# A change to a kernel

A Trainium2 kernel in Tile. Each change is traced through the code before it is run; then its result is given, and at the end why.

## The inputs

From the reference program:

~~~python
D_MODEL = 1024
BATCH = 1
SEQ = 512
DEPTH = 2
D_MIX = D_MODEL
N_MIXERS = 4
D_GROUP = D_MIX // N_MIXERS
HEAD_DIM = 64
N_HEADS = D_GROUP // HEAD_DIM
CONF_KERNEL = 31
SHORT_KERNEL = 3
POOL_WINDOWS = (2, 4, 8, 16)
POOL_GROUP = D_GROUP // len(POOL_WINDOWS)
CHUNK = 128
D_FF = 2816
N_IN_PIECES = 8
D_IN = N_IN_PIECES * D_GROUP
FFN_RESIDUAL = 0.5
EPS = 1e-6
kernel_name = "hybrid_macaron_parallel_conv_pool_gmlp"
_first_inputs = setup_inputs
_narrow_inputs = setup_inputs
~~~

The reference program's inputs, by name, type and shape:

~~~text
x: float32 [1, 512, 1024]
ffn1_norm: float32 [2, 1024]
ffn1_w1: float32 [2, 1024, 2816]
ffn1_w3: float32 [2, 1024, 2816]
ffn1_w2: float32 [2, 2816, 1024]
mix_norm: float32 [2, 1024]
w_in: float32 [2, 1024, 2048]
conf_conv_w: float32 [2, 31, 256]
conf_conv_b: float32 [2, 256]
conf_ln_g: float32 [2, 256]
conf_ln_b: float32 [2, 256]
sconv_w: float32 [2, 3, 256]
pool_w: float32 [2, 4, 64, 64]
pool_scale: float32 [2, 256]
gmlp_ln_g: float32 [2, 256]
gmlp_ln_b: float32 [2, 256]
gmlp_w_s: float32 [2, 4, 128, 128]
gmlp_b_s: float32 [2, 4, 128]
w_out: float32 [2, 1024, 1024]
ffn2_norm: float32 [2, 1024]
ffn2_w1: float32 [2, 1024, 2816]
ffn2_w3: float32 [2, 1024, 2816]
ffn2_w2: float32 [2, 2816, 1024]
final_norm: float32 [1024]
~~~

## The kernel

This version passes the check below.

~~~python
from contextlib import ExitStack
import numpy as np
import concourse.bass as bass
import concourse.tile as tile
from concourse import mybir
from concourse._compat import with_exitstack
from concourse.masks import make_identity
F32 = mybir.dt.float32
F32R = mybir.dt.float32r
AF = mybir.ActivationFunctionType
ALU = mybir.AluOpType
P = 128
T = 512
D = 1024
KD = D // P
DFF = 2816
KF = DFF // P
KH = KF // 2
DEPTH = 2
EPS = 1e-6
TAPS = 31
NB = T // P
WARM = 40
SUB = [(0, 2), (2, 2), (4, 2), (6, 2), (8, 2), (10, 1)]
MIX_ORDER = (4, 5, 2, 3, 6, 7)
C_CW = 0
C_CB = C_CW + 2 * TAPS
C_CG = C_CB + 2
C_CBB = C_CG + 2
C_SW = C_CBB + 2
C_PS = C_SW + 6
C_LAYER = C_PS + 2
C_IW = DEPTH * C_LAYER
C_R16 = C_IW + 2
C_ALL = C_R16 + 32
@with_exitstack
def trunk(ctx: ExitStack, tc: tile.TileContext, x, par, gains, tab, w13, w2, wi, wg, wo, out):
    nc = tc.nc
    V, S, G, PE = nc.vector, nc.scalar, nc.gpsimd, nc.tensor
    const = ctx.enter_context(tc.tile_pool(name="const", bufs=1))
    acts = ctx.enter_context(tc.tile_pool(name="acts", bufs=1))
    wts = ctx.enter_context(tc.tile_pool(name="wts", bufs=4))
    tmp = ctx.enter_context(tc.tile_pool(name="tmp", bufs=2))
    small = ctx.enter_context(tc.tile_pool(name="small", bufs=2))
    psm = ctx.enter_context(tc.tile_pool(name="psm", bufs=8, space=bass.MemoryType.PSUM))
    mean_w = const.tile([P, P], F32, name="mean_w")
    V.memset(mean_w, 1.0 / 256.0)
    ones = const.tile([P, 4], F32, name="ones")
    V.memset(ones, 1.0)
    expo = const.tile([P, 4], F32, name="expo")
    V.memset(expo, -0.5)
    warm = const.tile([P, 4], F32, name="warm")
    S.activation(warm, ones, AF.Silu)
    xt = [acts.tile([P, D], F32, name=f"x{b}", tag=f"x{b}") for b in range(NB)]
    def load_gain(i):
        g = tmp.tile([P, D], F32, tag="gain", name=f"gain{i}", bufs=1)
        nc.sync.dma_start(g, gains[i])
        return g
    for b in (2, 3):
        nc.sync.dma_start(xt[b], x[b])
    first_gain = load_gain(0)
    ident = const.tile([P, P], F32, name="ident")
    make_identity(nc, ident)
    def bank(name, shape=(P, T)):
        return psm.tile(list(shape), F32, tag="ps", name=name)
    def load(src, shape, name):
        raw = wts.tile(list(shape), F32, tag="raw", name=f"raw_{name}", bufs=4)
        nc.sync.dma_start(raw, src)
        return raw
    def split_w(raw, shape, name, pool=None, tags=("whi", "wlo")):
        pool = pool or wts
        hi = pool.tile(list(shape), F32R, tag=tags[0], name=f"whi_{name}")
        S.copy(hi, raw)
        lo = pool.tile(list(shape), F32R, tag=tags[1], name=f"wlo_{name}")
        V.tensor_tensor(lo, raw, hi.bitcast(F32), ALU.subtract)
        return hi, lo
    def load_w(src, ncol, name):
        return split_w(load(src, (P, ncol), name), (P, ncol), name)
    def mm3(ps, sh, sl, mh, ml, first, last, more=False):
        PE.matmul(ps, sh, mh, start=first, stop=False, skip_group_check=more)
        PE.matmul(ps, sh, ml, start=False, stop=False, skip_group_check=more)
        PE.matmul(ps, sl, mh, start=False, stop=last, skip_group_check=more)
    def rsqrt(v, n, name):
        y = small.tile([P, n], F32, tag=f"ry{n}", name=f"ry_{name}")
        G.tensor_tensor(y, v, expo[:, 0:n], ALU.pow)
        return y
    class Norm:
        def __init__(self, name, index):
            self.name, self.index = name, index
            self.ss, self.xn = {}, {}
            self.gain = None
            self.hi = self.lo = None
        def square(self, b, c):
            with tc.high_priority(offset=400):
                if b not in self.ss:
                    self.ss[b] = small.tile([P, 2], F32, tag="ss", name=f"ss_{self.name}{b}", bufs=4)
                sq = tmp.tile([P, T], F32, tag="sq", name=f"sq_{self.name}{b}{c}", bufs=1)
                S.activation(
                    sq, xt[b][:, c * T : (c + 1) * T], AF.Square, scale=1.0 / 32.0,
                    accum_out=self.ss[b][:, c : c + 1],
                )
        def scale(self, b):
            with tc.high_priority(offset=400):
                if self.gain is None:
                    self.gain = first_gain if self.index == 0 else load_gain(self.index)
                v = small.tile([P, 1], F32, tag="nv", name=f"nv_{self.name}{b}", bufs=4)
                ss = self.ss[b]
                V.tensor_scalar(v, ss[:, 0:1], ss[:, 1:2], EPS, ALU.add, ALU.add)
                y = rsqrt(v, 1, f"{self.name}{b}")
                xn = tmp.tile([P, D], F32, tag="xn", name=f"xn_{self.name}{b}")
                V.scalar_tensor_tensor(xn, xt[b], y, self.gain, ALU.mult, ALU.mult)
                self.xn[b] = xn
        def turn(self, b):
            with tc.high_priority(offset=400):
                if self.hi is None:
                    self.hi = [acts.tile([P, 4, T], F32R, tag=f"gh{q}", name=f"gh{q}_{self.name}") for q in range(2)]
                    self.lo = [acts.tile([P, 4, T], F32R, tag=f"gl{q}", name=f"gl{q}_{self.name}") for q in range(2)]
                s = slice(b * P, (b + 1) * P)
                for q in range(2):
                    ps = bank(f"pt_{self.name}{b}{q}", (P, 4, P))
                    for k in range(4):
                        c = (4 * q + k) * P
                        PE.transpose(ps[:, k], self.xn[b][:, c : c + P], ident)
                    S.copy(self.hi[q][:, :, s], ps)
                    V.tensor_tensor(self.lo[q][:, :, s], ps, self.hi[q][:, :, s].bitcast(F32), ALU.subtract)
        def h(self, k):
            return self.hi[k // 4][:, k % 4]
        def l(self, k):
            return self.lo[k // 4][:, k % 4]
        def last(self, b):
            self.scale(b)
            nc.sync.dma_start(out[b], self.xn[b])
    HALF = (slice(0, 256), slice(256, 512))
    def up(f, nrm, turns, name):
        a = [
            [acts.tile([P, n, T], F32, tag=f"a{h}{j}", name=f"a{h}{j}_{name}") for j, (_, n) in enumerate(SUB)]
            for h in range(2)
        ]
        s1, s2 = [], []
        def sums(j):
            n = SUB[j][1]
            a11, a21 = a[0][j][:, :, HALF[0]], a[0][j][:, :, HALF[1]]
            a22 = a[1][j][:, :, HALF[1]]
            t1 = acts.tile([P, n, 256], F32, tag=f"S{j}", name=f"s1_{name}{j}")
            V.tensor_tensor(t1, a21, a22, ALU.subtract)
            t2 = acts.tile([P, n, 256], F32, tag=f"U{j}", name=f"s2_{name}{j}")
            V.tensor_tensor(t2, t1, a11, ALU.subtract)
            V.tensor_tensor(a21, a11, a21, ALU.subtract)
            s1.append(t1)
            s2.append(t2)
        def out_of(p1, p3, h, j, i, k):
            sg = tmp.tile([P, T], F32, tag="sg", name=f"sg_{name}{k}", bufs=2)
            S.activation(sg, p1, AF.Silu)
            V.tensor_tensor(a[h][j][:, i], p3, sg, ALU.mult)
        order = [(h, j, i) for j, (_, n) in enumerate(SUB) for h in range(2) for i in range(n)]
        heads = []
        for h, j, i in order[:2]:
            k = h * KH + SUB[j][0] + i
            ps = [bank(f"p{e}_{name}{k}") for e in (1, 3)]
            w = [load_w(w13[f, k, e], D, f"{name}{'ab'[e]}{k}") for e in range(2)]
            heads.append((h, j, i, k, ps, w))
        for r in (1, 0):
            for _, _, _, _, ps, w in heads:
                for e in range(2):
                    for k in range(KD):
                        c = slice(k * P, (k + 1) * P)
                        mm3(
                            ps[e][:, HALF[r]], w[e][0][:, c], w[e][1][:, c],
                            nrm.h(k)[:, HALF[r]], nrm.l(k)[:, HALF[r]], k == 0, k == KD - 1,
                        )
            if r == 1:
                turns()
        for h, j, i, k, ps, _ in heads:
            out_of(ps[0], ps[1], h, j, i, k)
        for h, j, i in order[2:]:
            kf = h * KH + SUB[j][0] + i
            ps = []
            for e in range(2):
                w = load_w(w13[f, kf, e], D, f"{name}{'ab'[e]}{kf}")
                p = bank(f"p{2 * e + 1}_{name}{kf}")
                for k in range(KD):
                    c = slice(k * P, (k + 1) * P)
                    mm3(p, w[0][:, c], w[1][:, c], nrm.h(k), nrm.l(k), k == 0, k == KD - 1)
                ps.append(p)
            out_of(ps[0], ps[1], h, j, i, kf)
            if h == 1 and i == SUB[j][1] - 1:
                sums(j)
        return a, s1, s2
    def down(f, a, s1, s2, nxt, name, end=False):
        tt = [acts.tile([P, 4, T], F32, tag=("gh0", "gh1", "gl0")[q], name=f"tt{q}_{name}") for q in range(3)]
        def tview(j):
            n = SUB[j][1]
            return tt[j // 2][:, (j % 2) * 2 : (j % 2) * 2 + n]
        def piece(r, c, j, m):
            k, n = SUB[j]
            return load(w2[f, r, c, :, k : k + n], (P, n, T), f"{name}{m}{j}")
        def wsplit(raw, j, m):
            return split_w(raw, (P, SUB[j][1], T), f"{name}{m}{j}")
        def asplit(src, j, m):
            n = SUB[j][1]
            hi = acts.tile([P, n, 256], F32R, tag="ah", name=f"ah_{name}{m}{j}", bufs=6)
            S.copy(hi, src)
            lo = acts.tile([P, n, 256], F32R, tag="al", name=f"al_{name}{m}{j}", bufs=6)
            V.tensor_tensor(lo, src, hi.bitcast(F32), ALU.subtract)
            return hi, lo
        def product(banks, j, av, wv, more=False, tiles=(0, 1)):
            n = SUB[j][1]
            for t in tiles:
                ts = slice(t * P, (t + 1) * P)
                for i in range(n):
                    mm3(
                        banks[t], av[0][:, i, ts], av[1][:, i, ts], wv[0][:, i], wv[1][:, i],
                        not more and j == 0 and i == 0, j == len(SUB) - 1 and i == n - 1, more,
                    )
        def add(r, c, t, ps, sign):
            b = 2 * r + t
            xs = xt[b][:, c * T : (c + 1) * T]
            with tc.high_priority(offset=400):
                V.scalar_tensor_tensor(xs, ps, 0.5 * sign, xs, ALU.mult, ALU.add)
        def quarter(r, h, j):
            return a[h][j][:, :, HALF[r]]
        J = range(len(SUB))
        Z = [bank(f"pz{t}_{name}") for t in range(2)]
        X = [bank(f"px{t}_{name}") for t in range(2)]
        for j in J:
            b11 = piece(0, 0, j, "a")
            av, wv = asplit(quarter(0, 0, j), j, "a"), wsplit(b11, j, "a")
            product(X, j, av, wv)
            b12 = piece(0, 1, j, "b")
            V.tensor_tensor(tview(j), b11, b12, ALU.add)
            av, wv = asplit(s1[j], j, "b"), wsplit(tview(j), j, "b")
            product(Z, j, av, wv)
        for t in range(2):
            add(0, 0, t, X[t], 1)
            add(1, 1, t, Z[t], 1)
        Q = [bank(f"pq{t}_{name}") for t in range(2)]
        for j in J:
            b12, b22 = piece(0, 1, j, "c"), piece(1, 1, j, "d")
            V.tensor_tensor(b12, b12, b22, ALU.add)
            av, wv = asplit(quarter(1, 0, j), j, "c"), wsplit(b12, j, "c")
            product(Q, j, av, wv)
            V.tensor_tensor(tview(j), tview(j), b22, ALU.add)
            av, wv = asplit(s2[j], j, "d"), wsplit(tview(j), j, "d")
            product(X, j, av, wv, True)
        for t in range(2):
            add(1, 1, t, Q[t], -1)
            add(0, 1, t, X[t], -1)
            add(1, 0, t, X[t], 1)
            add(1, 1, t, X[t], -1)
            nxt.square(2 + t, 1)
        W = [bank(f"pw{t}_{name}") for t in range(2)]
        for j in J:
            b21 = piece(1, 0, j, "e")
            av, wv = asplit(quarter(0, 1, j), j, "e"), wsplit(b21, j, "e")
            V.tensor_tensor(s2[j], s2[j], quarter(0, 1, j), ALU.add)
            product(W, j, av, wv)
            V.tensor_tensor(tview(j), tview(j), b21, ALU.add)
            av, wv = asplit(quarter(1, 1, j), j, "f"), wsplit(tview(j), j, "f")
            product(Q, j, av, wv, True)
        for t in range(2):
            add(1, 0, t, Q[t], 1)
            nxt.square(2 + t, 0)
            if end:
                nxt.last(2 + t)
            else:
                nxt.scale(2 + t)
        for t in range(2):
            add(0, 0, t, W[t], 1)
            nxt.square(t, 0)
        held = []
        for j in J:
            b22 = piece(1, 1, j, "g")
            av, wv = asplit(s2[j], j, "g"), wsplit(b22, j, "g")
            if j < 4:
                product(Z, j, av, wv, True)
            else:
                held.append((j, av, wv))
            if j == 3 and not end:
                for t in range(2):
                    nxt.turn(2 + t)
        for t in range(2):
            for j, av, wv in held:
                product(Z, j, av, wv, True, (t,))
            add(0, 1, t, Z[t], 1)
            nxt.square(t, 1)
            if end:
                nxt.last(t)
            else:
                nxt.scale(t)
    def ffn(f, nrm, nxt, name, turns, end=False):
        down(f, *up(f, nrm, turns, name), nxt, name, end)
    class Scratch:
        def __init__(self, nm):
            self.nm = nm
            self.f32 = [f"S{j}" for j in range(5)] + [f"U{j}" for j in range(5)] + ["ah"] * 6 + ["al"] * 6
            self.pairs = {F32: ["a13", "a14"], F32R: [f"a0{j}" for j in range(5)] + [f"a1{j}" for j in range(3)]}
            self.half = {F32: None, F32R: None}
        def __call__(self, name, dt=F32, shape=(P, T)):
            if dt == F32 and self.f32:
                tag = self.f32.pop(0)
                return acts.tile(list(shape), F32, tag=tag, name=name, bufs=6 if tag in ("ah", "al") else 1)
            if self.half[dt] is None:
                pair = acts.tile([P, 2, T], dt, tag=self.pairs[dt].pop(0), name=f"pair_{name}")
                self.half[dt] = pair[:, 1]
                flat = pair[:, 0]
            else:
                flat = self.half[dt]
                self.half[dt] = None
            if len(shape) == 3:
                flat = flat.rearrange("p (a b) -> p a b", a=shape[1])
            return flat
    def mixers(l, nrm, nxt, turns):
        base = l * C_LAYER
        nm = f"L{l}"
        scratch = Scratch(nm)
        def col(c):
            return pt[:, c : c + 1]
        tg, tw, tp = (scratch(f"tab{i}_{nm}") for i in range(3))
        ws = scratch(f"ws_{nm}", shape=(P, 4, P))
        for i, t in enumerate((tg, tw, tp)):
            nc.sync.dma_start(t, tab[l, i])
        G.affine_select(
            ws, tw.rearrange("p (h t) -> p h t", t=P),
            pattern=[[0, 4], [1, P]], compare_op=ALU.is_ge, fill=0.0, base=0, channel_multiplier=-1,
        )
        def proj_w(mt):
            return load_w(wi[l, mt], D, f"{nm}i{mt}")
        def proj_mm(p, w, c=slice(0, T)):
            for k in range(KD):
                ks = slice(k * P, (k + 1) * P)
                mm3(p[:, c], w[0][:, ks], w[1][:, ks], nrm.h(k)[:, c], nrm.l(k)[:, c], k == 0, k == KD - 1)
        def proj(mt):
            w = proj_w(mt)
            p = bank(f"pi_{nm}{mt}")
            proj_mm(p, w)
            return p
        wgt = load_w(wg[l, :, 0:D], D, f"{nm}g0"), load_w(wg[l, :, D : 2 * D], D, f"{nm}g1")
        vn = [None, None]
        def values(bp):
            pv = bank(f"pgv_{nm}{bp}", (P, 2, 256))
            for bb in range(2):
                b = 2 * bp + bb
                bs = slice(b * P, (b + 1) * P)
                for k in range(KD):
                    w = wgt[k // 4]
                    c = slice((k % 4) * 256, (k % 4 + 1) * 256)
                    mm3(pv[:, bb, :], nrm.h(k)[:, bs], nrm.l(k)[:, bs], w[0][:, c], w[1][:, c], k == 0, k == KD - 1)
            vt = scratch(f"gv_{nm}{bp}", shape=(P, 2, 256))
            st = small.tile([P, 2, 6], F32, tag="bst", name=f"bst_{nm}{bp}")
            mv = small.tile([P, 2, 2], F32, tag="bmv", name=f"bmv_{nm}{bp}")
            var = small.tile([P, 2], F32, tag="bva", name=f"bva_{nm}{bp}")
            for bb in range(2):
                V.bn_stats(st[:, bb], pv[:, bb])
                V.bn_aggr(mv[:, bb], st[:, bb])
            V.tensor_scalar_add(var, mv[:, :, 1], EPS)
            rs = rsqrt(var, 2, f"gl_{nm}{bp}")
            V.scalar_tensor_tensor(var, mv[:, :, 0], -1.0, rs, ALU.mult, ALU.mult)
            for bb in range(2):
                S.activation(
                    vt[:, bb], pv[:, bb], AF.Identity, bias=var[:, bb : bb + 1], scale=rs[:, bb : bb + 1]
                )
            V.tensor_tensor(vt, vt, tg[:, None, 0:256].broadcast_to([P, 2, 256]), ALU.mult)
            V.tensor_tensor(vt, vt, tg[:, None, 256:512].broadcast_to([P, 2, 256]), ALU.add)
            vn[bp] = vt
        ya = []
        def gated(j, pg, pv):
            g = scratch(f"cg_{nm}{j}")
            S.activation(g, pg, AF.Sigmoid)
            v = scratch(f"cv_{nm}{j}")
            V.tensor_tensor(v, pv, g, ALU.mult)
            ya.append((v, g))
        values(1)
        wgate, wval = proj_w(2), proj_w(0)
        pg, pv = bank(f"pi_{nm}2"), bank(f"pi_{nm}0")
        proj_mm(pg, wgate, HALF[1])
        proj_mm(pv, wval, HALF[1])
        turns()
        proj_mm(pg, wgate, HALF[0])
        proj_mm(pv, wval, HALF[0])
        gated(0, pg, pv)
        pg = proj(3)
        gated(1, pg, proj(1))
        values(0)
        mix = {}
        def pool(j):
            pp = proj(10 + j)
            xp = scratch(f"px_{nm}{j}")
            S.copy(xp, pp)
            bufs = [scratch(f"pw_{nm}{j}{i}") for i in range(2)]
            cur = xp
            for i, w in enumerate((1, 2) if j == 0 else (1, 2, 4, 8)):
                nx = bufs[i % 2]
                if i < (1 if j == 0 else 3):
                    S.copy(nx[:, 0:w], cur[:, 0:w])
                    V.tensor_tensor(nx[:, w:], cur[:, w:], cur[:, : T - w], ALU.add)
                else:
                    S.copy(nx[0:64], cur[0:64])
                    S.copy(nx[64:P, 0:w], cur[64:P, 0:w])
                    V.tensor_tensor(nx[64:P, w:], cur[64:P, w:], cur[64:P, : T - w], ALU.add)
                cur = nx
            d = bufs[0]
            n = slice(0, 16)
            V.tensor_tensor(d[:, n], cur[:, n], pt[:, C_R16 + 16 * j : C_R16 + 16 * j + 16], ALU.mult)
            V.tensor_tensor(d[:, n], d[:, n], xp[:, n], ALU.subtract)
            V.scalar_tensor_tensor(d[:, 16:], cur[:, 16:], col(C_IW + j), xp[:, 16:], ALU.mult, ALU.subtract)
            return d
        def pooled(j, d):
            py = bank(f"py_{nm}{j}")
            PE.matmul(py, tp[:, 256 + j * P : 256 + (j + 1) * P], d, start=True, stop=True)
            hi = scratch(f"yc_{nm}{j}h", F32R)
            S.activation(hi, py, AF.Copy, scale=col(base + C_PS + j))
            lo = scratch(f"yc_{nm}{j}l", F32R)
            V.scalar_tensor_tensor(lo, py, col(base + C_PS + j), hi.bitcast(F32), ALU.mult, ALU.subtract)
            mix[4 + j] = hi, lo
        def split2(t, name):
            hi = scratch(f"{name}h", F32R)
            S.copy(hi, t)
            lo = scratch(f"{name}l", F32R)
            V.tensor_tensor(lo, t, hi.bitcast(F32), ALU.subtract)
            return hi, lo
        def sconv(j, between):
            pc = proj(6 + j)
            c = scratch(f"sc_{nm}{j}")
            S.copy(c, pc)
            px = proj(8 + j)
            between()
            V.tensor_tensor(c, px, c, ALU.mult)
            acc = scratch(f"sa_{nm}{j}")
            for kk in range(3):
                cw = col(base + C_SW + j * 3 + 2 - kk)
                if kk == 0:
                    S.activation(acc, c, AF.Copy, scale=cw)
                else:
                    V.scalar_tensor_tensor(
                        acc[:, kk:], c[:, : T - kk], cw, acc[:, kk:], ALU.mult, ALU.add
                    )
            pb = proj(4 + j)
            V.tensor_tensor(acc, pb, acc, ALU.mult)
            mix[2 + j] = split2(acc, f"yb_{nm}{j}")
        def gating(j):
            pu = proj(12 + j)
            u = scratch(f"gu_{nm}{j}")
            S.copy(u, pu)
            pm = bank(f"pm_{nm}{j}")
            for b in range(NB):
                for hh in range(2):
                    h = 2 * j + hh
                    PE.matmul(
                        pm[hh * 64 : (hh + 1) * 64, b * P : (b + 1) * P],
                        vn[b // 2][:, b % 2, h * 64 : (h + 1) * 64],
                        ws[:, h, :],
                        start=True, stop=True,
                    )
            y = scratch(f"yd_{nm}{j}")
            V.tensor_tensor(
                y.rearrange("p (n t) -> p n t", t=P), pm.rearrange("p (n t) -> p n t", t=P),
                tp[:, None, j * P : (j + 1) * P].broadcast_to([P, NB, P]), ALU.add,
            )
            V.tensor_tensor(y, y, u, ALU.mult)
            mix[6 + j] = split2(y, f"yd_{nm}{j}")
        ds = [pool(j) for j in range(2)]
        for j in range(2):
            sconv(j, lambda: pooled(j, ds[j]))
        for j in range(2):
            gating(j)
        wr, pw = {}, {}
        def fetch(c):
            for i in range(3):
                src = wo[l, c, :, 2 * i : 2 * i + 2]
                raw = load(src, (P, 2, T), f"{nm}o{c}{i}")
                wr[c, i] = split_w(raw, (P, 2, T), f"{nm}o{c}{i}")
        def part(b, c):
            pw[b, c] = bank(f"po_{nm}{b}{c}")
            bs = slice(b * P, (b + 1) * P)
            for i in range(3):
                for e in range(2):
                    hi, lo = mix[MIX_ORDER[2 * i + e]]
                    mm3(
                        pw[b, c], hi[:, bs], lo[:, bs], wr[c, i][0][:, e], wr[c, i][1][:, e],
                        i == 0 and e == 0, False,
                    )
        fetch(0)
        for kk in range(TAPS):
            for j in range(2):
                v, acc = ya[j]
                cw = col(base + C_CW + j * TAPS + TAPS - 1 - kk)
                if kk == 0:
                    S.activation(acc, v, AF.Identity, bias=col(base + C_CB + j), scale=cw)
                else:
                    V.scalar_tensor_tensor(acc[:, kk:], v[:, : T - kk], cw, acc[:, kk:], ALU.mult, ALU.add)
        part(2, 0)
        part(3, 0)
        pmn = bank(f"pmn_{nm}")
        for j in range(2):
            PE.matmul(pmn, mean_w, ya[j][1], start=(j == 0), stop=(j == 1))
        part(0, 0)
        part(1, 0)
        for j in range(2):
            V.tensor_tensor(ya[j][1], ya[j][1], pmn, ALU.subtract)
            S.activation(ya[j][0], ya[j][1], AF.Square)
        pst = bank(f"pst_{nm}")
        for b in range(NB):
            for j in range(2):
                PE.matmul(
                    pst[:, b : b + 1], ya[j][0][:, b * P : (b + 1) * P], ones[:, 0:1],
                    start=(j == 0), stop=(j == 1),
                )
        fetch(1)
        part(2, 1)
        v4 = small.tile([P, NB], F32, tag="rv4", name=f"rv_{nm}")
        V.tensor_scalar(v4, pst[:, 0:NB], 1.0 / 256.0, EPS, ALU.mult, ALU.add)
        rc = rsqrt(v4, NB, f"cl_{nm}")
        pr = bank(f"pr_{nm}")
        for b in range(NB):
            PE.transpose(pr[:, b * P : (b + 1) * P], rc[:, b : b + 1].broadcast_to([P, P]), ident)
        part(3, 1)
        for j in range(2):
            y, sg = ya[j][1], ya[j][0]
            g, b = col(base + C_CG + j), col(base + C_CBB + j)
            V.tensor_tensor(y, y, pr, ALU.mult)
            S.activation(sg, y, AF.Sigmoid, bias=b, scale=g)
            V.tensor_scalar(y, y, g, b, ALU.mult, ALU.add)
            V.tensor_tensor(y, y, sg, ALU.mult)
            mix[j] = split2(y, f"ya_{nm}{j}")
        wa = []
        for c in range(2):
            raw = load(wo[l, c, :, 6:8], (P, 2, T), f"{nm}oa{c}")
            wa.append(split_w(raw, (P, 2, T), f"{nm}oa{c}", acts, (f"gh{c}", f"gl{c}")))
        part(0, 1)
        part(1, 1)
        for b in (2, 3, 0, 1):
            bs = slice(b * P, (b + 1) * P)
            for c in range(2):
                for e in range(2):
                    hi, lo = mix[e]
                    mm3(pw[b, c], hi[:, bs], lo[:, bs], wa[c][0][:, e], wa[c][1][:, e], False, e == 1)
                with tc.high_priority(offset=400):
                    xs = xt[b][:, c * T : (c + 1) * T]
                    V.tensor_tensor(xs, pw[b, c], xs, ALU.add)
                nxt.square(b, c)
            nxt.scale(b)
        for b in (2, 3):
            nxt.turn(b)
    ctx.enter_context(tc.manual_schedule(engines={mybir.EngineType.PE}))
    pd = bank("pd")
    for i in range(WARM):
        PE.matmul(pd[:, 0:P], mean_w, mean_w, start=True, stop=True)
    nrm = Norm("n0", 0)
    for b in (2, 3):
        for c in range(2):
            nrm.square(b, c)
        nrm.scale(b)
    for b in (0, 1):
        nc.sync.dma_start(xt[b], x[b])
    for b in (0, 1):
        for c in range(2):
            nrm.square(b, c)
        nrm.scale(b)
    pt = const.tile([P, C_ALL], F32, name="pt")
    nc.sync.dma_start(pt, par)
    for b in (2, 3):
        nrm.turn(b)
    for l in range(DEPTH):
        def turns(nrm=nrm):
            for b in (0, 1):
                nrm.turn(b)
        nx = Norm(f"m{l}", 3 * l + 1)
        ffn(2 * l, nrm, nx, f"f{l}a", turns)
        nrm = nx
        def turns(nrm=nrm):
            for b in (0, 1):
                nrm.turn(b)
        nx = Norm(f"b{l}", 3 * l + 2)
        mixers(l, nrm, nx, turns)
        nrm = nx
        def turns(nrm=nrm):
            for b in (0, 1):
                nrm.turn(b)
        nx = Norm(f"a{l + 1}", 3 * l + 3)
        ffn(2 * l + 1, nrm, nx, f"f{l}b", turns, end=l + 1 == DEPTH)
        nrm = nx
def _lay_out(a):
    f = {k: np.asarray(v) for k, v in a.items()}
    L = DEPTH
    def cols(v):
        return v.reshape(-1, P).T
    par = np.zeros((P, C_ALL), np.float32)
    tab = np.zeros((L, 3, P, T), np.float32)
    for l in range(L):
        b = l * C_LAYER
        par[:, b + C_CW : b + C_CW + 2 * TAPS] = (
            f["conf_conv_w"][l].reshape(TAPS, 2, P).transpose(2, 1, 0).reshape(P, -1)
        )
        par[:, b + C_CB : b + C_CB + 2] = cols(f["conf_conv_b"][l])
        par[:, b + C_CG : b + C_CG + 2] = cols(f["conf_ln_g"][l])
        par[:, b + C_CBB : b + C_CBB + 2] = cols(f["conf_ln_b"][l])
        par[:, b + C_SW : b + C_SW + 6] = (
            f["sconv_w"][l].reshape(3, 2, P).transpose(2, 1, 0).reshape(P, -1)
        )
        par[:, b + C_PS : b + C_PS + 2] = cols(f["pool_scale"][l])
        tab[l, 0, :, 0:256] = f["gmlp_ln_g"][l][None]
        tab[l, 0, :, 256:512] = f["gmlp_ln_b"][l][None]
        tab[l, 2, :, 0:256] = (
            np.repeat(f["gmlp_b_s"][l], 64, axis=0).reshape(2, P, P).transpose(1, 0, 2).reshape(P, -1)
        )
        tab[l, 1] = f["gmlp_w_s"][l].transpose(2, 0, 1).reshape(P, -1)
        pw = tab[l, 2, :, 256:512].reshape(P, 2, P)
        for g in range(4):
            r = slice((g % 2) * 64, (g % 2) * 64 + 64)
            pw[r, g // 2, r] = f["pool_w"][l, g]
    for j, (wa, wb) in enumerate(((2, 4), (8, 16))):
        for r, w in ((slice(0, 64), wa), (slice(64, P), wb)):
            par[r, C_IW + j] = 1.0 / w
            par[r, C_R16 + 16 * j : C_R16 + 16 * j + 16] = 1.0 / np.minimum(np.arange(1, 17), w)
    def up(w):
        return w.reshape(KD, P, KF, P).transpose(2, 1, 0, 3).reshape(KF, P, D)
    def tiles(w, m):
        k = w.shape[0] // P
        return w.reshape(k, P, m, P).transpose(2, 1, 0, 3).reshape(m, P, k * P)
    norms, w13, w2 = [], [], []
    for l in range(L):
        norms += [f["ffn1_norm"][l], f["mix_norm"][l], f["ffn2_norm"][l]]
        for n in ("ffn1", "ffn2"):
            w13.append(np.stack([up(f[f"{n}_w1"][l]), up(f[f"{n}_w3"][l])], axis=1))
            w2.append(f[f"{n}_w2"][l].reshape(2, KH, P, 2, T).transpose(0, 3, 2, 1, 4))
    norms.append(f["final_norm"])
    gains = np.stack([np.broadcast_to(v, (P, D)) for v in norms])
    wi = np.stack([tiles(f["w_in"][l][:, : 14 * P], 14) for l in range(L)])
    wg = np.stack(
        [f["w_in"][l][:, 14 * P :].reshape(KD, P, 256).transpose(1, 0, 2).reshape(P, -1) for l in range(L)]
    )
    wt = np.stack([f["w_out"][l].reshape(KD, P, 2, T).transpose(2, 1, 0, 3) for l in range(L)])
    wo = wt[:, :, :, list(MIX_ORDER) + [0, 1]]
    c = np.ascontiguousarray
    return {
        "x": c(f["x"].reshape(NB, P, D)), "par": par, "gains": c(gains), "tab": tab,
        "w13": c(np.stack(w13)), "w2": c(np.stack(w2)), "wi": c(wi), "wg": c(wg), "wo": c(wo),
    }
def kernel(**inputs):
    import concourse.bacc as bacc
    from concourse.bass_utils import run_bass_kernel_spmd
    arrays = _lay_out(inputs)
    nc = bacc.Bacc("TRN2", target_bir_lowering=False, num_devices=1)
    args = [
        nc.dram_tensor(n, a.shape, mybir.dt.from_np(a.dtype), kind="ExternalInput").ap()
        for n, a in arrays.items()
    ]
    args.append(nc.dram_tensor("out", (NB, P, D), F32, kind="ExternalOutput").ap())
    with tile.TileContext(nc) as tc:
        trunk(tc, *args)
    r = run_bass_kernel_spmd(nc, [arrays], core_ids=[0])
    return np.ascontiguousarray(r.results[0]["out"].reshape(1, T, D))
~~~

## The check

Each version is built for the chip and then run in the instruction-level simulator with its race detector on. The run must end, and the outputs must be finite and agree with the reference within bounds. A version can fail by a data race, a semaphore race, a deadlock, NaN or inf, wrong values, a read of memory that it has not written, or a refusal by the build. The simulator fills memory that was never written with NaN and refuses most reads of bytes that still belong to an earlier tile. Tile gives a tile its slot at its first write; tiles of one tag take their slots in the order in which the code first writes them, while other ready work may be reordered; a deadlock over slots is found when the kernel is built. The race detector takes semaphore waits and drains, with what follows from them, as order. Queue order serves between TensorE's matmuls and transposes, except in the row-tile case below; on another engine it does not order a compute instruction's write after an earlier compute instruction's read, whatever the distance. It also counts as data races, when nothing orders them, two engines on one PSUM bank and 32-partition quadrant, reads included; two matmuls from different row tiles of one tiling mode into one bank and quadrant; and two Pool instructions in which different Q7 cores both read or both write the same 16 partitions, the cores being counted from each operand's start partition. A wait on an engine's compute instruction covers its earlier compute instructions. Most reads of SBUF or PSUM bytes last written under another tensor's name are refused, padding included.

## Change 1, to the kernel above

~~~diff
--- before.py
+++ after.py
@@ -39,7 +39,7 @@
     V, S, G, PE = nc.vector, nc.scalar, nc.gpsimd, nc.tensor
     const = ctx.enter_context(tc.tile_pool(name="const", bufs=1))
     acts = ctx.enter_context(tc.tile_pool(name="acts", bufs=1))
-    wts = ctx.enter_context(tc.tile_pool(name="wts", bufs=4))
+    wts = ctx.enter_context(tc.tile_pool(name="wts", bufs=3))
     tmp = ctx.enter_context(tc.tile_pool(name="tmp", bufs=2))
     small = ctx.enter_context(tc.tile_pool(name="small", bufs=2))
     psm = ctx.enter_context(tc.tile_pool(name="psm", bufs=8, space=bass.MemoryType.PSUM))
@@ -64,7 +64,7 @@
     def bank(name, shape=(P, T)):
         return psm.tile(list(shape), F32, tag="ps", name=name)
     def load(src, shape, name):
-        raw = wts.tile(list(shape), F32, tag="raw", name=f"raw_{name}", bufs=4)
+        raw = wts.tile(list(shape), F32, tag="raw", name=f"raw_{name}", bufs=5)
         nc.sync.dma_start(raw, src)
         return raw
     def split_w(raw, shape, name, pool=None, tags=("whi", "wlo")):
@@ -87,9 +87,11 @@
     class Norm:
         def __init__(self, name, index):
             self.name, self.index = name, index
+            self.quarters = index % 3 != 1
             self.ss, self.xn = {}, {}
             self.gain = None
-            self.hi = self.lo = None
+            self.op = {}
+            self.t = {}
         def square(self, b, c):
             with tc.high_priority(offset=400):
                 if b not in self.ss:
@@ -110,23 +112,75 @@
                 xn = tmp.tile([P, D], F32, tag="xn", name=f"xn_{self.name}{b}")
                 V.scalar_tensor_tensor(xn, xt[b], y, self.gain, ALU.mult, ALU.mult)
                 self.xn[b] = xn
+        def turned(self, b, q):
+            ps = bank(f"pt_{self.name}{b}{q}", (P, 4, P))
+            for k in range(4):
+                c = (4 * q + k) * P
+                PE.transpose(ps[:, k], self.xn[b][:, c : c + P], ident)
+            return ps
+        def operand(self, key, tag):
+            t = acts.tile([P, 2, 4, 256], F32R, tag=tag, name=f"{key}_{self.name}")
+            self.op[key] = t[:, 0], t[:, 1]
+            return self.op[key]
+        def sum_tile(self, key, j):
+            self.t[key] = acts.tile([P, 4, 256], F32, tag=f"SU{j}", name=f"{key}f_{self.name}")
+            return self.t[key]
         def turn(self, b):
+            if not self.quarters:
+                with tc.high_priority(offset=400):
+                    if "h0" not in self.op:
+                        for q in range(2):
+                            for e, p in enumerate("hl"):
+                                self.op[f"{p}{q}"] = acts.tile(
+                                    [P, 4, T], F32R, tag=f"q{2 * q + e}", name=f"g{p}{q}_{self.name}"
+                                )
+                    s = slice(b * P, (b + 1) * P)
+                    for q in range(2):
+                        ps = self.turned(b, q)
+                        hi, lo = self.op[f"h{q}"], self.op[f"l{q}"]
+                        S.copy(hi[:, :, s], ps)
+                        V.tensor_tensor(lo[:, :, s], ps, hi[:, :, s].bitcast(F32), ALU.subtract)
+                return
+            r = b // 2
+            s = slice(b % 2 * P, (b % 2 + 1) * P)
+            n = f"B{{}}{r + 1}"
+            if n.format(1) not in self.op:
+                if r == 1:
+                    self.operand("B12", "q3")
+                    self.operand("B22", "q2")
+                    self.sum_tile("B12", 0)
+                    self.sum_tile("B22", 1)
+                else:
+                    self.operand("B11", "q0")
+                    self.operand("B21", "q4")
+                    self.sum_tile("T4", 3)
+            ps = []
             with tc.high_priority(offset=400):
-                if self.hi is None:
-                    self.hi = [acts.tile([P, 4, T], F32R, tag=f"gh{q}", name=f"gh{q}_{self.name}") for q in range(2)]
-                    self.lo = [acts.tile([P, 4, T], F32R, tag=f"gl{q}", name=f"gl{q}_{self.name}") for q in range(2)]
-                s = slice(b * P, (b + 1) * P)
                 for q in range(2):
-                    ps = bank(f"pt_{self.name}{b}{q}", (P, 4, P))
-                    for k in range(4):
-                        c = (4 * q + k) * P
-                        PE.transpose(ps[:, k], self.xn[b][:, c : c + P], ident)
-                    S.copy(self.hi[q][:, :, s], ps)
-                    V.tensor_tensor(self.lo[q][:, :, s], ps, self.hi[q][:, :, s].bitcast(F32), ALU.subtract)
+                    ps.append(self.turned(b, q))
+                    hi, lo = self.op[n.format(q + 1)]
+                    S.copy(hi[:, :, s], ps[q])
+                    V.tensor_tensor(lo[:, :, s], ps[q], hi[:, :, s].bitcast(F32), ALU.subtract)
+            t = self.t
+            if r == 1:
+                S.copy(t["B12"][:, :, s], ps[0])
+                S.copy(t["B22"][:, :, s], ps[1])
+            else:
+                t1, t2, t4 = t["B12"][:, :, s], t["B22"][:, :, s], t["T4"][:, :, s]
+                V.tensor_tensor(t1, ps[0], t1, ALU.subtract)
+                V.scalar_tensor_tensor(t2, t1, -1.0, t2, ALU.mult, ALU.subtract)
+                V.scalar_tensor_tensor(t4, t2, -1.0, ps[1], ALU.mult, ALU.subtract)
+        def third(self):
+            V.tensor_tensor(self.sum_tile("T3", 2), self.t["B22"], self.t["B12"], ALU.subtract)
+            self.split("T3", "T3", "q6")
+        def split(self, key, of, tag):
+            hi, lo = self.operand(key, tag)
+            S.copy(hi, self.t[of])
+            V.tensor_tensor(lo, self.t[of], hi.bitcast(F32), ALU.subtract)
         def h(self, k):
-            return self.hi[k // 4][:, k % 4]
+            return self.op[f"h{k // 4}"][:, k % 4]
         def l(self, k):
-            return self.lo[k // 4][:, k % 4]
+            return self.op[f"l{k // 4}"][:, k % 4]
         def last(self, b):
             self.scale(b)
             nc.sync.dma_start(out[b], self.xn[b])
@@ -136,71 +190,129 @@
             [acts.tile([P, n, T], F32, tag=f"a{h}{j}", name=f"a{h}{j}_{name}") for j, (_, n) in enumerate(SUB)]
             for h in range(2)
         ]
-        s1, s2 = [], []
+        s1, s2 = {}, {}
         def sums(j):
             n = SUB[j][1]
             a11, a21 = a[0][j][:, :, HALF[0]], a[0][j][:, :, HALF[1]]
             a22 = a[1][j][:, :, HALF[1]]
-            t1 = acts.tile([P, n, 256], F32, tag=f"S{j}", name=f"s1_{name}{j}")
-            V.tensor_tensor(t1, a21, a22, ALU.subtract)
-            t2 = acts.tile([P, n, 256], F32, tag=f"U{j}", name=f"s2_{name}{j}")
-            V.tensor_tensor(t2, t1, a11, ALU.subtract)
+            t = acts.tile([P, 2, n, 256], F32, tag=f"SU{j}", name=f"s_{name}{j}")
+            s1[j], s2[j] = t[:, 0], t[:, 1]
+            V.tensor_tensor(s1[j], a21, a22, ALU.subtract)
+            V.tensor_tensor(s2[j], s1[j], a11, ALU.subtract)
             V.tensor_tensor(a21, a11, a21, ALU.subtract)
-            s1.append(t1)
-            s2.append(t2)
-        def out_of(p1, p3, h, j, i, k):
-            sg = tmp.tile([P, T], F32, tag="sg", name=f"sg_{name}{k}", bufs=2)
-            S.activation(sg, p1, AF.Silu)
-            V.tensor_tensor(a[h][j][:, i], p3, sg, ALU.mult)
-        order = [(h, j, i) for j, (_, n) in enumerate(SUB) for h in range(2) for i in range(n)]
-        heads = []
-        for h, j, i in order[:2]:
-            k = h * KH + SUB[j][0] + i
-            ps = [bank(f"p{e}_{name}{k}") for e in (1, 3)]
-            w = [load_w(w13[f, k, e], D, f"{name}{'ab'[e]}{k}") for e in range(2)]
-            heads.append((h, j, i, k, ps, w))
+        W = (P, 2, 4, P)
+        def quarters(i):
+            return {
+                (m, k): load(w13[f, i, m, k], W, f"{name}{i}{m}{k}") for m in range(2) for k in range(2)
+            }
+        i = KH - 1
+        raw = quarters(i)
+        w = {}
+        for n, (m, k) in enumerate(((0, 0), (0, 1), (1, 0), (1, 1))):
+            hi = wts.tile(list(W), F32R, tag="whi" if n < 3 else "sum", name=f"whi_{name}{i}{m}{k}", bufs=3 if n < 3 else 1)
+            S.copy(hi, raw[m, k])
+            lo = wts.tile(list(W), F32R, tag="wlo" if n < 3 else "raw", name=f"wlo_{name}{i}{m}{k}", bufs=3 if n < 3 else 5)
+            V.tensor_tensor(lo, raw[m, k], hi.bitcast(F32), ALU.subtract)
+            w[m, k] = hi, lo
+        ps = {(m, e): bank(f"p{2 * e + 1}_{name}{i}{m}") for m in range(2) for e in range(2)}
         for r in (1, 0):
-            for _, _, _, _, ps, w in heads:
+            for m in range(2):
                 for e in range(2):
                     for k in range(KD):
-                        c = slice(k * P, (k + 1) * P)
+                        hi, lo = w[m, k // 4]
+                        g = nrm.op[f"B{k // 4 + 1}{r + 1}"]
                         mm3(
-                            ps[e][:, HALF[r]], w[e][0][:, c], w[e][1][:, c],
-                            nrm.h(k)[:, HALF[r]], nrm.l(k)[:, HALF[r]], k == 0, k == KD - 1,
+                            ps[m, e][:, HALF[r]], hi[:, e, k % 4], lo[:, e, k % 4],
+                            g[0][:, k % 4], g[1][:, k % 4], k == 0, k == KD - 1,
                         )
             if r == 1:
+                nrm.third()
                 turns()
-        for h, j, i, k, ps, _ in heads:
-            out_of(ps[0], ps[1], h, j, i, k)
-        for h, j, i in order[2:]:
-            kf = h * KH + SUB[j][0] + i
-            ps = []
+        for m in range(2):
+            sg = tmp.tile([P, T], F32, tag="sg", name=f"sg_{name}{i}{m}", bufs=1)
+            S.activation(sg, ps[m, 0], AF.Silu)
+            V.tensor_tensor(a[m][-1][:, 0], ps[m, 1], sg, ALU.mult)
+        sums(len(SUB) - 1)
+        nrm.split("T2", "B22", "q1")
+        nrm.split("T1", "B12", "q5")
+        nrm.split("T4", "T4", "q3")
+        def product(p, wv, key, first, last):
+            hi, lo = wv
+            g = nrm.op[key]
             for e in range(2):
-                w = load_w(w13[f, kf, e], D, f"{name}{'ab'[e]}{kf}")
-                p = bank(f"p{2 * e + 1}_{name}{kf}")
-                for k in range(KD):
-                    c = slice(k * P, (k + 1) * P)
-                    mm3(p, w[0][:, c], w[1][:, c], nrm.h(k), nrm.l(k), k == 0, k == KD - 1)
-                ps.append(p)
-            out_of(ps[0], ps[1], h, j, i, kf)
-            if h == 1 and i == SUB[j][1] - 1:
+                for k in range(4):
+                    mm3(
+                        p[:, e], hi[:, e, k], lo[:, e, k], g[0][:, k], g[1][:, k],
+                        first and e == 0 and k == 0, last and k == 3, not first,
+                    )
+        def gate(sg, p1, p3, to, sign):
+            S.activation(sg, p1, AF.Silu, scale=sign)
+            if sign > 0:
+                V.tensor_tensor(to, p3, sg, ALU.mult)
+            else:
+                V.scalar_tensor_tensor(to, p3, sign, sg, ALU.mult, ALU.mult)
+        for i in range(KH - 1):
+            j, jj = i // 2, i % 2
+            to = {(m, r): a[m][j][:, jj, HALF[r]] for m in range(2) for r in range(2)}
+            raw = quarters(i)
+            a11, a12, a21, a22 = (raw[m, k] for m in range(2) for k in range(2))
+            nm = f"{name}{i}"
+            def sw(t, m):
+                return split_w(t, W, f"{nm}{m}")
+            X, Wb, Z = (bank(f"p{x}_{nm}", (P, 2, 256)) for x in "xwz")
+            sn = tmp.tile([P, 2, 2, 256], F32, tag="xn", name=f"sn_{nm}")
+            s5 = tmp.tile([P, 2, 256], F32, tag="sq", name=f"s5_{nm}", bufs=1)
+            product(X, sw(a11, "a"), "B11", True, True)
+            S.copy(sn[:, 0], X)
+            p1 = wts.tile(list(W), F32, tag="sum", name=f"sum_{nm}", bufs=1)
+            V.tensor_tensor(p1, a21, a22, ALU.add)
+            product(Wb, sw(a12, "b"), "B21", True, True)
+            V.tensor_tensor(a21, a11, a21, ALU.add)
+            V.tensor_tensor(a11, p1, a11, ALU.add)
+            product(X, sw(a11, "c"), "T2", False, True)
+            V.tensor_tensor(a12, a11, a12, ALU.add)
+            S.copy(sn[:, 1], X)
+            V.tensor_tensor(sn[:, 0], Wb, sn[:, 0], ALU.add)
+            gate(sn[:, 0, 0], sn[:, 0, 0], sn[:, 0, 1], to[0, 0], 1.0)
+            product(Z, sw(p1, "d"), "T1", True, True)
+            S.copy(s5, Z)
+            product(X, sw(a21, "e"), "T3", False, True)
+            V.tensor_tensor(s5, X, s5, ALU.add)
+            gate(s5[:, 0], s5[:, 0], s5[:, 1], to[1, 1], -1.0)
+            product(Z, sw(a12, "f"), "B22", False, True)
+            V.tensor_tensor(sn[:, 1], Z, sn[:, 1], ALU.add)
+            gate(sn[:, 1, 0], sn[:, 1, 0], sn[:, 1, 1], to[0, 1], 1.0)
+            product(X, sw(a22, "g"), "T4", False, True)
+            sg = tmp.tile([P, 256], F32, tag="sg", name=f"sg_{nm}", bufs=1)
+            gate(sg, X[:, 0], X[:, 1], to[1, 0], -1.0)
+            if jj == 1:
                 sums(j)
         return a, s1, s2
     def down(f, a, s1, s2, nxt, name, end=False):
-        tt = [acts.tile([P, 4, T], F32, tag=("gh0", "gh1", "gl0")[q], name=f"tt{q}_{name}") for q in range(3)]
+        tt = [acts.tile([P, 4, T], F32, tag=f"q{q}", name=f"tt{q}_{name}") for q in range(3)]
         def tview(j):
             n = SUB[j][1]
             return tt[j // 2][:, (j % 2) * 2 : (j % 2) * 2 + n]
+        def add_on(j, r, c):
+            k, n = SUB[j]
+            G.dma_start(tview(j), w2[f, r, c, :, k : k + n], accum_op=ALU.add)
         def piece(r, c, j, m):
             k, n = SUB[j]
             return load(w2[f, r, c, :, k : k + n], (P, n, T), f"{name}{m}{j}")
         def wsplit(raw, j, m):
             return split_w(raw, (P, SUB[j][1], T), f"{name}{m}{j}")
+        made = []
         def asplit(src, j, m):
             n = SUB[j][1]
-            hi = acts.tile([P, n, 256], F32R, tag="ah", name=f"ah_{name}{m}{j}", bufs=6)
+            if len(made) % 2 == 0:
+                tag = f"q{4 + len(made) // 2 % 3}"
+                t = acts.tile([P, 2, 2, 2 * 256], F32R, tag=tag, name=f"as_{name}{m}{j}")
+            else:
+                t = made[-1]
+            e = len(made) % 2
+            made.append(t)
+            hi, lo = (t[:, e, x, : n * 256].rearrange("p (n t) -> p n t", n=n) for x in range(2))
             S.copy(hi, src)
-            lo = acts.tile([P, n, 256], F32R, tag="al", name=f"al_{name}{m}{j}", bufs=6)
             V.tensor_tensor(lo, src, hi.bitcast(F32), ALU.subtract)
             return hi, lo
         def product(banks, j, av, wv, more=False, tiles=(0, 1)):
@@ -239,7 +351,7 @@
             V.tensor_tensor(b12, b12, b22, ALU.add)
             av, wv = asplit(quarter(1, 0, j), j, "c"), wsplit(b12, j, "c")
             product(Q, j, av, wv)
-            V.tensor_tensor(tview(j), tview(j), b22, ALU.add)
+            add_on(j, 1, 1)
             av, wv = asplit(s2[j], j, "d"), wsplit(tview(j), j, "d")
             product(X, j, av, wv, True)
         for t in range(2):
@@ -254,7 +366,7 @@
             av, wv = asplit(quarter(0, 1, j), j, "e"), wsplit(b21, j, "e")
             V.tensor_tensor(s2[j], s2[j], quarter(0, 1, j), ALU.add)
             product(W, j, av, wv)
-            V.tensor_tensor(tview(j), tview(j), b21, ALU.add)
+            add_on(j, 1, 0)
             av, wv = asplit(quarter(1, 1, j), j, "f"), wsplit(tview(j), j, "f")
             product(Q, j, av, wv, True)
         for t in range(2):
@@ -292,20 +404,19 @@
     class Scratch:
         def __init__(self, nm):
             self.nm = nm
-            self.f32 = [f"S{j}" for j in range(5)] + [f"U{j}" for j in range(5)] + ["ah"] * 6 + ["al"] * 6
-            self.pairs = {F32: ["a13", "a14"], F32R: [f"a0{j}" for j in range(5)] + [f"a1{j}" for j in range(3)]}
-            self.half = {F32: None, F32R: None}
+            self.free = {
+                F32: [(f"SU{j}", 2) for j in range(5)] + [("SU5", 1), ("a05", 1), ("a15", 1)]
+                + [(f"a{h}{j}", 2) for j in range(4) for h in range(2)],
+                F32R: [("q4", 4), ("q5", 4), ("q6", 4), ("a04", 2), ("a14", 2)],
+            }
+            self.left = {F32: [], F32R: []}
         def __call__(self, name, dt=F32, shape=(P, T)):
-            if dt == F32 and self.f32:
-                tag = self.f32.pop(0)
-                return acts.tile(list(shape), F32, tag=tag, name=name, bufs=6 if tag in ("ah", "al") else 1)
-            if self.half[dt] is None:
-                pair = acts.tile([P, 2, T], dt, tag=self.pairs[dt].pop(0), name=f"pair_{name}")
-                self.half[dt] = pair[:, 1]
-                flat = pair[:, 0]
-            else:
-                flat = self.half[dt]
-                self.half[dt] = None
+            left = self.left[dt]
+            if not left:
+                tag, n = self.free[dt].pop(0)
+                t = acts.tile([P, n, T], dt, tag=tag, name=f"scr_{name}")
+                left.extend(t[:, i] for i in range(n))
+            flat = left.pop(0)
             if len(shape) == 3:
                 flat = flat.rearrange("p (a b) -> p a b", a=shape[1])
             return flat
@@ -525,7 +636,7 @@
         wa = []
         for c in range(2):
             raw = load(wo[l, c, :, 6:8], (P, 2, T), f"{nm}oa{c}")
-            wa.append(split_w(raw, (P, 2, T), f"{nm}oa{c}", acts, (f"gh{c}", f"gl{c}")))
+            wa.append(split_w(raw, (P, 2, T), f"{nm}oa{c}", acts, (f"q{2 * c}", f"q{2 * c + 1}")))
         part(0, 1)
         part(1, 1)
         for b in (2, 3, 0, 1):
@@ -613,7 +724,7 @@
             par[r, C_IW + j] = 1.0 / w
             par[r, C_R16 + 16 * j : C_R16 + 16 * j + 16] = 1.0 / np.minimum(np.arange(1, 17), w)
     def up(w):
-        return w.reshape(KD, P, KF, P).transpose(2, 1, 0, 3).reshape(KF, P, D)
+        return w.reshape(2, 4, P, 2, KH, P).transpose(4, 3, 0, 2, 1, 5)
     def tiles(w, m):
         k = w.shape[0] // P
         return w.reshape(k, P, m, P).transpose(2, 1, 0, 3).reshape(m, P, k * P)
@@ -621,7 +732,7 @@
     for l in range(L):
         norms += [f["ffn1_norm"][l], f["mix_norm"][l], f["ffn2_norm"][l]]
         for n in ("ffn1", "ffn2"):
-            w13.append(np.stack([up(f[f"{n}_w1"][l]), up(f[f"{n}_w3"][l])], axis=1))
+            w13.append(np.stack([up(f[f"{n}_w1"][l]), up(f[f"{n}_w3"][l])], axis=4))
             w2.append(f[f"{n}_w2"][l].reshape(2, KH, P, 2, T).transpose(0, 3, 2, 1, 4))
     norms.append(f["final_norm"])
     gains = np.stack([np.broadcast_to(v, (P, D)) for v in norms])
~~~

### Trace

1. The hunks in order.
- `wts` default `bufs` 4→3, which sizes tags `whi` and `wlo`.
- `raw` `bufs` 4→5.
- `Norm` gains `quarters`, `op`, `t`.
- `turn` is rewritten: operands on `q0`–`q6`, fp32 sums on `SU0`–`SU3`; `third`, `split` added.
- `up`: `S`/`U` merge into `SU{j}`; column `i=10` is computed directly; `i=0..9` use seven products in banks `X`, `Wb`, `Z`, with tags `sum`, `xn`, `sq`, `sg`.
- `down`: `tt` on `q0`–`q2`, `asplit` on `q4`–`q6`, two adds become `add_on`, an accumulating GpSimd DMA.
- `Scratch` free lists are rewritten.
- `wa` moves to `q0`–`q3`.
- `w13` becomes `[f, i, m, k, P, e, 4, P]`.

2. Does SBUF fit? `acts` before: x 16, `gh`/`gl` 32, `a` 44, `S`/`U` 22, `ah`/`al` 24, total 138 KiB. After: 16 + 7×8 + 44 + 22 = 138. `wts`: 16+16+16 = 48 before, `raw` 20 + `whi` 12 + `wlo` 12 + `sum` 4 = 48 after. `tmp` loses one 2 KiB `sg` slot. The total shrinks by 2048 bytes.

3. Layout. `reshape(2, 4, P, 2, KH, P).transpose(4, 3, 0, 2, 1, 5)` gives (i, m, k, p, kk, col); stacking at axis 4 puts `e` after p. `w13[f, i, m, k]` is (P, 2, 4, P) = `W`, and ff tile `m*11+i` matches `a[m]`.

4. The `B` operands. Tokens 2, 3 (`r=1`) write `B12`, `B22` and their fp32 copies. `third` forms T3 = B22−B12 before `turns()`, whose writes to `t1`, `t2` Tile orders after that read. Then T1 = B11−B12, T2 = B12−B11−B22, T4 = B11−B12+B22−B21. Each `s` half is written before `split` reads the full 256 columns. Every VectorE instruction takes one PSUM tensor input at most.

5. The algebra, by coefficient of each A. X1 = A11·B11; adding `Wb` gives C11. X2 = X1 + (A11+A21+A22)·T2; Z1 = (A21+A22)·T1; X3 = X2 + (A11+A21)·T3.
- X3+Z1: A11 → 0, A21 → −B12, A22 → −B22, so −C22, gated with sign −1.
- X2 + Z1 + (sum of all four)·B22: A11 → B12, A12 → B22, A21 and A22 → 0, so C12.
- X3 + A22·T4: A21 → −B11, A22 → −B21, so −C21.
`silu(−p1)·(−p3)` restores the sign. The values agree with the plain product.

6. PSUM flags in `product`. With `first`, only `e == 0 and k == 0` has `start`. The Trainium skill, PSUM — Partial Sum Buffer, states that the first-matmul flag clears the bits of the whole bank, and that a later matmul without it overwrites where a bit is clear; so `p[:, 1]` starts clean. `last and k == 3` also stops at `e=0`, after which `e=1` goes on with `start=False` and `skip_group_check=False`. The lines of that group check are left out.

7. Slots in `up`. The direct column holds three `whi`, one `sum`, three `wlo` and one `raw` for the fourth `lo`: four loads plus that tile fill five `raw` slots. Trip `i=0` loads into the four freed ones. Each `sw` result is read by one `product` only, so three slots rotate through trips 0 to 9. `T4` on `q3` follows `B12`, last read at `r=1`. `sums(0)` at `i=1` takes `SU0` after `split("T1", ...)`; `sums(3)` at `i=7` takes `SU3` after `split("T4", ...)`. Banks peak at 4 + 2 of 8. No cycle arises here.

8. Slots in `down`. `asplit` runs 12+12+12+6 = 42 times; calls 36–41 give tiles 18, 19, 20 on `q4`, `q5`, `q6`, so held `j=4,5` share `q6` alone. They hold two of three `whi` slots. `nxt.turn(2+t)` at `j == 3` needs `q0`–`q3` (`tt` last read by the "f" splits) or `q2`, `q3`, `SU0`, `SU1` (last read by "g" at `j=0,1`); all these readers come earlier in the code.

9. `add_on`. The Trainium skill, DMA: Bandwidth & Descriptors, ties accumulation during a DMA to the GpSimd queue and warns that it must wait beside other accesses of the same bytes. It is issued on `G`; `tview(j)` was written in the first loop by `V.tensor_tensor(tview(j), b11, b12, ALU.add)`, and Tile tracks the tile's readers and writers. Source `w2[f, 1, 1]` equals `b22`, `w2[f, 1, 0]` equals `b21`.

10. `Scratch`. F32 requests: 4+2+4+6+4+4 = 24 of 29. F32R: 4+4+4+4 = 16 of 12+4 = 16. Both lists suffice, the second exactly.

11. Do three `whi` slots serve `mixers`, whose loads the diff leaves alone? `load_w` calls `split_w` with the pool default, now 3. First writes in code order:
- `wgt = load_w(... g0), load_w(... g1)`: slots 1 and 2.
- `values(1)` reads both (`w = wgt[k // 4]`).
- `wgate, wval = proj_w(2), proj_w(0)`: `wgate` takes slot 3; `wval` needs a fourth.
TensorE order from there: `proj_mm(pg, wgate, HALF[1])`, `proj_mm(pv, wval, HALF[1])`, `turns()`, `proj_mm(pg, wgate, HALF[0])`, `proj_mm(pv, wval, HALF[0])`, `proj(3)`, `proj(1)`, `values(0)`.
The last reader of `wgate` is its `HALF[0]` product; the last reader of both `wgt` tiles is `values(0)`. All lie after `proj_mm(pv, wval, HALF[1])`. The kernel enters `tc.manual_schedule(engines={mybir.EngineType.PE})`, read here as holding TensorE to code order. So `S.copy(hi, raw)` for `wval` waits for a slot, the slot waits for a later matmul, and that matmul stands behind the one that needs `wval`. `wlo` has the same cycle. Four tiles were live at this point with `bufs=4`, an exact fit; `raw` at 5 holds only the unsplit data and gives no relief.

12. The rest of `mixers`. `fetch(0)` holds three `whi` tiles, all four `part(b, 0)` precede the first reader of `fetch(1)`, so three slots do there. `wa` on `q0`–`q3` follows the last `proj` in `gating`, and `nxt.turn(2)` follows the last `wa` matmul.

13. Weighing. Space, layout, algebra and the tag reuse in `up` and `down` close. The group check of step 6 is undecided on the printed lines. The slot cycle of step 11 is certain with TensorE in code order, arises in layer 0, and is of the kind found when the kernel is built, ahead of anything the simulator could report. The forecast is a deadlock over the `whi`/`wlo` slots at `wval`.

Verdict before the run: it deadlocks (chance of passing: 4 in 100).

### Result

The version deadlocked.

~~~text
DeadlockException: Deadlock detected!
Tile whi_L0i0_3859 (needed by I-3860, InstTensorCopy from kernel.py::73) is waiting for a slot of tag 'whi' of pool 'wts' (bufs=3); all of that tag's slots are held by whi_L0g0_3776, whi_L0g1_3782, whi_L0i2_3853.
Tile raw_L0i6_4210 (needed by I-4211, InstDMACopy from kernel.py::68) is waiting for a slot of tag 'raw' of pool 'wts' (bufs=5); all of that tag's slots are held by raw_L0i0_3857, raw_L0i10_4121, raw_L0i11_4164, raw_L0i1_4023, raw_L0i3_3992.
Tile gain3_8311 (needed by I-8312, InstDMACopy from kernel.py::57) is waiting for a slot of tag 'gain' of pool 'tmp' (bufs=1); all of that tag's slots are held by gain2_4837.
If the tiles on a line above must be live at the same time, raise bufs= for their tag or give some of them another tag.
  line 760, in kernel: with tile.TileContext(nc) as tc:
~~~

## Trying a fix

Step 11 found it: `whi_L0i0` is `wval`, and the holders `whi_L0g0`, `whi_L0g1`, `whi_L0i2` are both `wgt` tiles and `wgate`, filling `bufs=3`. The `raw` and `gain` lines fit loads queued behind it. A fourth pair needs other bytes; four slots per tag would cost 8 KiB more.

~~~diff
--- before.py
+++ after.py
@@ -407,5 +407,5 @@
             self.free = {
                 F32: [(f"SU{j}", 2) for j in range(5)] + [("SU5", 1), ("a05", 1), ("a15", 1)]
-                + [(f"a{h}{j}", 2) for j in range(4) for h in range(2)],
+                + [(f"a{h}{j}", 2) for j in range(3) for h in range(2)],
                 F32R: [("q4", 4), ("q5", 4), ("q6", 4), ("a04", 2), ("a14", 2)],
             }
@@ -482,5 +482,6 @@
             ya.append((v, g))
         values(1)
-        wgate, wval = proj_w(2), proj_w(0)
+        wgate = proj_w(2)
+        wval = split_w(load(wi[l, 0], (P, D), f"{nm}i0"), (P, D), f"{nm}i0", acts, ("a03", "a13"))
         pg, pv = bank(f"pi_{nm}2"), bank(f"pi_{nm}0")
         proj_mm(pg, wgate, HALF[1])
~~~

`wval` takes `a03` and `a13`, 4 KiB each, whose earlier readers lie in `down` and whose next writers lie in the following `up`. F32 scratch keeps 25 pieces for 24 requests. SBUF does not grow. Three `whi` slots then hold `wgt` and `wgate`; `proj(3)` reuses `wgate`'s slot after its `HALF[0]` product. The main risk is a hidden second fault: the group check at `e=1` in `product`, or the accumulating DMA. Chance of passing: 72 in 100.

The patched version stopped with an error in the simulator.

~~~text
RuntimeError: I-543: start=False matmul into px_f0a0_522 outside an open accumulation group in that PSUM bank (none started, already stopped, or the data belongs to another group): missing start=True?
~~~

### A second try, on top of the first

The first fault is gone: the build ends, and the fault it hid, left open in step 6, now shows. The tile `px_f0a0` is `X` of trip 0 in `up`. Its first product, `product(X, sw(a11, "a"), "B11", True, True)`, opens the bank's group at `e=0, k=0`. The argument `last and k == 3` is already true at `e=0`, so the group closes there. The first matmul of `e=1` then has `start=False` and, since `not first` is false, no skip: I-543 is likely that one. `Wb` and `Z` go through the same line. A start at `e=1` would clear the bits of `p[:, 0]`, and the later products into `X` and `Z` would overwrite it. The repair tried here keeps one group open over both halves and closes it after the last matmul.

~~~diff
--- before.py
+++ after.py
@@ -244,5 +244,5 @@
                     mm3(
                         p[:, e], hi[:, e, k], lo[:, e, k], g[0][:, k], g[1][:, k],
-                        first and e == 0 and k == 0, last and k == 3, not first,
+                        first and e == 0 and k == 0, last and e == 1 and k == 3, not first,
                     )
         def gate(sg, p1, p3, to, sign):
~~~

One start at `e=0, k=0` and one stop at `e=1, k=3` now bracket all 24 matmuls of a first product, so `e=1` meets an open group and cleared bits, which it overwrites. Every read of `X`, `Wb` and `Z` follows the stop. The risk is that the simulator follows groups by the bytes written rather than by the bank, which the message's wording speaks against; the accumulating DMA and the tag reuse also remain unproved by a run. Chance of passing: 77 in 100.

The patched version passed the check.

The run confirms that the `wval` move and the widened group pass together; no run tested the stop hunk alone, and the patched version was not run on a chip. The patch cures the slot cycle by giving `wval` its own bytes. The stop hunk mends where the group is declared to end; `last_mm` has no observable effect on hardware, so the values stay the same, and that hunk only satisfies the simulator's group check, whose lines are left out. The change is kept whole, at the price of spare scratch: F32 views fall from 29 to 25.

## Why change 1 failed

The rule of the first fault comes from the code and the build's message: tiles of one tag that are live together need a slot each. The unchanged lines of `mixers` were protected by the pool default of `bufs=4`, which fitted exactly; the change lowered that default to 3.

The second fault has its own rule, given by the simulator's message. A matmul with `start=False` and no skip must fall inside an accumulation group that is open in its PSUM bank, and a stop without the skip closes the group. The old `up` never met it, since each of its banks held one output with one start and one stop per range of columns. The new `product` puts two outputs in one bank under a single start, so its single stop belongs after the last matmul of the second. The Trainium skill, PSUM — Partial Sum Buffer, states that the last-matmul flag has no observable effect, so this fault lies in the group that the code declares, not in the sums.

On a chip. The build stops while the instructions are being ordered, so no program exists and nothing reaches a chip.

The trace in hindsight. The forecast was right. Step 11 decided it: the three holders and the waiting tile it named are those of the message. The counts recount: `acts` 138 KiB on both sides, `wts` 48, 42 `asplit` calls, 24 of 29 and 16 of 16 views. Step 11 rested on a reading of `tc.manual_schedule`, whose lines are left out; the deadlock at `whi_L0i0` agrees with that reading. The cycle on `wlo` is not in the message, and no run tested it apart.

Step 6 left the group check open for want of its lines. The first try's run settled it: the check refuses the early stop, so the change would have failed even with enough slots. The patched version, with one stop after `e=1`, passes, which bears out the layout, algebra and flags of steps 3 to 6 and the accumulating DMA of step 9 as far as the check goes.

To carry over. When a pool's default `bufs` is lowered, list every tag that takes the default, in functions the diff leaves alone too, and count the tiles of that tag that are live at once in TensorE code order. A tile read again much later, as `wgt` is by `values(0)`, holds its slot across all loads in between. Where one start serves two outputs in a bank, check that the stop comes after the last matmul of both that does not skip the group check.
